# A change to a kernel

A Trainium2 kernel in raw Bass. Each change is traced through the code before it is run; then its result is given, and at the end why.

## The inputs

From the reference program:

~~~python
D_MODEL = 1024
BATCH = 1
SEQ = 1024
DEPTH = 2
DEC_BATCH = 8
DEC_SEQ = 1
PAST_LEN = 1024
PAGE_SIZE = 128
S5_WIDTH = D_MODEL // 2
S5_GROUP = 16
S5_GROUPS = S5_WIDTH // S5_GROUP
S5_STATE = 64
MLSTM_WIDTH = D_MODEL - S5_WIDTH
MLSTM_HEAD_DIM = 128
MLSTM_HEADS = MLSTM_WIDTH // MLSTM_HEAD_DIM
MLSTM_CHUNK = 64
ATT_HEAD_DIM = 128
ATT_HEADS = D_MODEL // ATT_HEAD_DIM
ATT_KV_HEADS = 2
ATT_GROUP = ATT_HEADS // ATT_KV_HEADS
ATT_WIDTH = ATT_HEADS * ATT_HEAD_DIM
IDX_HEADS = 8
IDX_DIM = 64
TOPK_MAX = 256
Q_BLOCK = 128
D_FF = 4 * D_MODEL
EPS = 1e-6
IN0_SIZES = (S5_WIDTH, MLSTM_WIDTH, MLSTM_WIDTH, MLSTM_WIDTH, MLSTM_WIDTH, MLSTM_HEADS, MLSTM_HEADS)
IN1_SIZES = (ATT_WIDTH, ATT_KV_HEADS * ATT_HEAD_DIM, ATT_KV_HEADS * ATT_HEAD_DIM, IDX_HEADS * IDX_DIM, IDX_DIM, IDX_HEADS)
IN0_WIDTH = sum(IN0_SIZES)
IN1_WIDTH = sum(IN1_SIZES)
kernel_name = "hybrid_s5_mlstm_dsa_decoder_step"
~~~

The reference program's inputs, by name, type and shape:

~~~text
x_prompt: float32 [1, 1024, 1024]
x_sample: float32 [8, 1, 1024]
state_s5_re: float32 [8, 32, 64]
state_s5_im: float32 [8, 32, 64]
state_mlstm_c: float32 [8, 4, 128, 128]
state_mlstm_n: float32 [8, 4, 128]
state_mlstm_m: float32 [8, 4]
cache_k: float32 [80, 128, 2, 128]
cache_v: float32 [80, 128, 2, 128]
cache_kidx: float32 [80, 128, 64]
page_table: int32 [8, 8]
norm_mix: float32 [2, 1024]
norm_mlp: float32 [2, 1024]
norm_final: float32 [1024]
w_in0: float32 [1024, 2568]
s5_lam_re: float32 [32, 64]
s5_lam_im: float32 [32, 64]
s5_log_dt: float32 [32]
s5_b_re: float32 [32, 64, 16]
s5_b_im: float32 [32, 64, 16]
s5_c_re: float32 [32, 16, 64]
s5_c_im: float32 [32, 16, 64]
s5_d: float32 [512]
w_glu: float32 [512, 512]
b_glu: float32 [512]
b_igate: float32 [4]
b_fgate: float32 [4]
w_out0: float32 [1024, 1024]
w_in1: float32 [1024, 2120]
w_out1: float32 [1024, 1024]
w_up: float32 [2, 1024, 4096]
w_down: float32 [2, 4096, 1024]
~~~

## The kernel

This version passes the check below. Parts that the changes do not touch are left out, as marked.

~~~python
import math
from contextlib import ExitStack
import concourse.bass as bass
import concourse.mybir as mybir
F32 = mybir.dt.float32
F32R = mybir.dt.float32r
I32 = mybir.dt.int32
ALU = mybir.AluOpType
ACT = mybir.ActivationFunctionType
AX_X = mybir.AxisListType.X
P = 128
D = 1024
KT = D // P
T = 1024
B = 8
N = T + B
CHUNKS = 3
CH = N // CHUNKS
# ... lines 19 to 35 left out
AH = 8
KVH = 2
AG = AH // KVH
# ... lines 39 to 41 left out
PAGE = 128
PAGES = 8
PAST = PAGE * PAGES
SB = B * PAGES
NEG = -1e30
class Signal:
    def __init__(self, ctx, nc, name, stage):
        self.sem = ctx.enter_context(nc.semaphore(name))
        self.stage = stage
        self.counts = []
    def at(self, n):
        return n + sum(count for stage, count in self.counts if stage < self.stage.now)
    def passed(self, n):
        self.counts.append((self.stage.now, n))
# ... lines 56 to 78 left out
class Machine:
    def __init__(self, ctx, nc, ins, outs):
        self.nc, self.ctx = nc, ctx
        self.ins, self.outs = ins, outs
# ... lines 83 to 90 left out
        self.inv_rms = sb("inv_rms", [P, N])
        self.mark = sb("mark", [P, 4])
        self.ident = sb("ident", [P, P])
# ... lines 94 to 106 left out
        self.ps = [self.ps_pair[b // 2][:, (b % 2) * 512:(b % 2) * 512 + 512] for b in range(8)]
        def signal(name):
            return Signal(ctx, nc, name, self.stage)
# ... lines 110 to 129 left out
        self.pe_a = signal("pe_a")
        self.pe_b = signal("pe_b")
        self.pe_c = signal("pe_c")
        self.pe_d = signal("pe_d")
        self.pe_e = signal("pe_e")
        self.act_a = signal("act_a")
# ... lines 136 to 151 left out
        self.dve_b = signal("dve_b")
        self.dve_c = signal("dve_c")
        self.dve_d = signal("dve_d")
        self.dve_e = signal("dve_e")
# ... lines 156 to 178 left out
        self.y_out = [signal(f"y_out{half}") for half in range(2)]
        self.fin_set = signal("fin_set")
        self.gained = signal("gained")
        self.glu_in = [signal(f"glu_in{k}") for k in range(4)]
# ... lines 183 to 188 stand in the diff
        self.tanh_done = signal("tanh_done")
        self.gelu_done = signal("gelu_done")
        self.page_in = [signal(f"page_in{b}") for b in range(B)]
    def block(self):
# ... lines 193 to 292 left out
def token_cols(n):
    return slice(n * CH, (n + 1) * CH)
def phase_load_x(m):
# ... lines 296 to 302 left out
    with nc.Block() as block:
# ... lines 304 to 313 left out
        def _(pool):
            nc.gpsimd.memset(m.ident[:], 0.0)
# ... lines 316 to 318 left out
            nc.gpsimd.affine_select(out=m.ident[:], in_=m.ident[:], compare_op=ALU.not_equal, fill=1.0,
# ... lines 320 to 323 left out
        def _(pe):
            pe.wait_ge(m.consts_set.sem, m.consts_set.at(1))
            for t in range(TB):
# ... lines 327 to 329 left out
                for k in range(KT):
                    last = nc.tensor.transpose(m.ps_pair[t % 3][:, k * P:(k + 1) * P], x_tok[:, t, k * P:(k + 1) * P], m.ident[:])
                last.then_inc(m.pe_a.sem, 1)
            pe.wait_ge(m.dma_c.sem, m.dma_c.at(16))
            for k in range(KT):
                last = nc.tensor.transpose(m.ps[6][:, k * B:(k + 1) * B], x_smp[:, k * P:(k + 1) * P], m.ident[0:B, 0:B])
            pe.wait_ge(m.norm_g.sem, m.norm_g.at(80))
            nc.tensor.transpose(m.ps[7][:, 0:48], m.vec_rows[:], m.ident[0:48, 0:48]).then_inc(m.pe_b.sem, 1)
# ... lines 338 to 354 left out
        def _(dve):
            V = nc.vector
            V.memset(m.inv_rms[:, 0:1], 0.0).then_inc(m.set_free.sem, 2)
            V.memset(m.inv_rms[:, 1:2], 0.0).then_inc(m.unit_done.sem, 2)
            V.memset(m.inv_rms[:, 2:3], 0.0).then_inc(m.w_split.sem, 2)
# ... lines 360 to 392 left out
def split(pool, m, x, hi, lo):
    pieces = [slice(k, k + 2) for k in range(0, KT, 2)]
    one = m.ones[:, 0:x.shape[2]].unsqueeze(1).to_broadcast([P, 2, x.shape[2]])
# ... lines 396 to 399 left out
        last = m.nc.gpsimd.tensor_tensor(parts(lo[:, k]), x[:, k], hi[:, k], ALU.subtract)
# ... lines 401 to 407 left out
def unit_matmuls(pe, m, slot, j, x_hi, x_lo, ready=None):
    banks = [m.ps[3 * slot + c][:, 0:CH] for c in range(CHUNKS)]
    pe.wait_ge(m.w_split.sem, m.w_split.at(2 * j + slot + 1))
    pe.wait_ge(m.set_free.sem, m.set_free.at(2 * j + slot + 1))
    for k in range(KT):
        if ready:
            ready(k)
        last = product_parts(m.nc, banks, m.w_hi[:, slot, k, :], m.w_lo[:, slot, k, :], x_hi[:, k], x_lo[:, k],
# ... lines 416 to 424 left out
def low_tile(dve, m, x_hi, x_lo, gain, k, before=0):
# ... lines 426 to 428 left out
def square_tile(act, m, k, before=0):
    if k >= 3:
        act.wait_ge(m.sq_used.sem, m.sq_used.at(before * (KT - 1) + k - 2))
    m.nc.scalar.activation(m.sq[k % 2] if k else m.inv_rms[:], m.resid[:, k, :], ACT.Square).then_inc(m.sq_done.sem, 1)
def add_square(dve, m, k, before=0):
    dve.wait_ge(m.sq_done.sem, m.sq_done.at(before * KT + k + 1))
    if k:
        dve.drain()
        m.nc.vector.tensor_tensor(m.inv_rms[:], m.inv_rms[:], m.sq[k % 2], ALU.add).then_inc(m.sq_used.sem, 1)
# ... lines 438 to 442 left out
def last_tile_act(act, m, gain):
# ... lines 444 to 447 left out
    m.nc.scalar.activation(m.inv_rms[:], m.inv_rms[:], ACT.Sqrt).then_inc(m.inv_done.sem, 1)
def last_tile_dve(dve, m, gain):
    low_tile(dve, m, m.x_hi, m.x_lo, gain, KT - 1)
    add_square(dve, m, KT - 1)
    for c in range(CHUNKS):
        dve.wait_ge(m.ssq_done.sem, m.ssq_done.at(c + 1))
        ins = m.nc.vector.tensor_scalar(m.inv_rms[:, token_cols(c)], m.ps[6 + c % 2][:, 0:CH], 1.0 / D, EPS, ALU.mult, ALU.add)
# ... lines 455 to 457 left out
    m.nc.vector.reciprocal(m.inv_rms[:], m.inv_rms[:]).then_inc(m.mean_set.sem, 1)
    dve.wait_ge(m.inv_done.sem, m.inv_done.at(1))
def first_units(pe, m):
    nc = m.nc
    tile_ready = norm_ready(pe, m)
    def ready(k):
        if k == KT - 2:
            pe.wait_ge(m.sq_used.sem, m.sq_used.at(KT - 1))
            for c in range(CHUNKS):
                if c == 2:
                    pe.wait_ge(m.mean_part.sem, m.mean_part.at(1))
                nc.tensor.matmul(m.ps[6 + c % 2][:, 0:CH], m.ones[:], m.inv_rms[:, token_cols(c)], start=True, stop=True
# ... lines 470 to 485 left out
        self.at = 0
    def take(self, *shape, parts=P):
        n = math.prod(shape)
        ap = self.flat[0:parts, self.at:self.at + n]
        self.at += n
        assert self.at <= self.flat.shape[1], self.at
        names = "abcd"[:len(shape)]
        spec = " ".join(names)
        return ap if len(shape) == 1 else ap.rearrange(f"p ({spec}) -> p {spec}", **dict(zip(names[1:], shape[1:])))
# ... lines 495 to 503 left out
    at = a.at
# ... lines 505 to 542 left out
    at = {}
# ... lines 544 to 588 left out
def phase_in0(m):
# ... lines 590 to 602 left out
    top, bot = slice(0, GS), slice(GS, P)
# ... lines 604 to 619 left out
    def quad(b):
        return slice(QUAD * b, QUAD * b + QUAD)
    with m.block() as block:
# ... lines 623 to 700 left out
        def _(pe):
# ... lines 702 to 707 left out
            def lam():
                begin("lam", 0)
                pe.wait_ge(m.dma_a.sem, m.dma_a.at(80))
                for part in range(2):
                    last = nc.tensor.transpose(bank("lam", 0)[:, G * part:G * part + G], s.lam_rows[:, part, :],
                                               m.ident[0:G, 0:G])
                last.then_inc(m.side_done.sem, 1)
            def s0():
                begin("s0", 0)
                pe.wait_ge(m.dma_c.sem, m.dma_c.at(48))
                for turned in range(2):
                    for a in range(2):
                        last = nc.tensor.transpose(bank("s0", 0)[:, P * (2 * turned + a):P * (2 * turned + a) + P],
                                                   s.s0_rows[:, a, GS * turned:GS * turned + P], m.ident[:])
                last.then_inc(m.side_done.sem, 1)
            def c(part):
                begin("c", part)
                pe.wait_ge(m.dma_b.sem, m.dma_b.at(64))
                for t in range(4):
                    last = nc.tensor.transpose(bank("c", part)[:, P * t:P * t + P], s.c_rows[:, part, t, :], m.ident[:])
                last.then_inc(m.side_done.sem, 1)
            def et(i):
                begin("et", i)
                pe.wait_ge(m.e_set.sem, m.e_set.at(i + 1))
                for n in range(QUAD):
                    last = nc.tensor.transpose(bank("et", i)[:, P * n:P * n + P], s.e[:, QUAD * i + n], m.ident[:])
# ... lines 734 to 770 left out
            def final(_):
# ... lines 772 to 774 left out
                nc.tensor.transpose(out[0:G, 0:P], s.bp[:, :, NC], m.ident[:])
                for a in range(2):
                    last = nc.tensor.transpose(out[:, P + P * a:2 * P + P * a],
                                               s.sv[:, 4 * a:4 * a + 4, :].rearrange("p b g -> p (b g)"), m.ident[:])
# ... lines 779 to 799 left out
            for step in range(KT):
                last = product_parts(nc, [m.ps[chunk][0:36, 0:CH] for chunk in range(CHUNKS)], m.last_hi[:, step],
# ... lines 802 to 804 left out
        def _(act):
# ... lines 806 to 817 left out
            def load_u():
# ... lines 819 to 821 left out
                for step in range(SC):
                    rows = slice(P - GC * step - GC, P - GC * step)
# ... lines 824 to 826 left out
            def et(i):
                done(act, "et", i)
                nc.scalar.copy(s.et[:, quad(i)].rearrange("p g n -> p (g n)"), bank("et", i)).then_inc(free("et", i), 1)
            def k(half):
                done(act, "k", half)
                nc.scalar.copy(s.kall[:, half * (G // 2):(half + 1) * (G // 2)].rearrange("p g c -> p (g c)"),
                               bank("k", half)[:, 0:G // 2 * GC]).then_inc(free("k", half), 1)
                if half:
                    both_freed(act, "k", 1)
                    act.dma_start(m.k_dram[:, :, 0:(SC - 1) * GC], s.zeros[0:GC].unsqueeze(1).to_broadcast([GC, G, (SC - 1) * GC])
# ... lines 837 to 840 left out
            def m1(i):
                done(act, "m1", i)
                g0, g1 = tri[i]
                nc.scalar.copy(s.bp[:, g0:g1, 1:BW], bank("m1", i)[:, 0:UW * (g1 - g0)].rearrange("p (g n) -> p g n", n=UW)
# ... lines 845 to 849 left out
            def y(i):
                done(act, "y", i)
                g0, g1 = tri[i]
                nc.scalar.copy(s.u[:, g0:g1, 0:YW], bank("y", i)[:, 0:YW * (g1 - g0)].rearrange("p (g n) -> p g n", n=YW)
                               ).then_inc(free("y", i), 1)
                for half in range(2):
                    g = slice(half * (G // 2), (half + 1) * (G // 2))
# ... lines 857 to 862 left out
            def final(_):
                done(act, "fin", 0)
                out = bank("fin", 0)
                nc.scalar.copy(fin[0:G, 0:P], out[0:G, 0:P])
                nc.scalar.copy(fin[:, P:3 * P], out[:, P:3 * P]).then_inc(m.fin_set.sem, 1)
# ... lines 868 to 900 left out
        def _(dve):
# ... lines 902 to 908 left out
            V.tensor_tensor(diag, m.ident[:].unsqueeze(1).to_broadcast([P, TB, P]),
                            root[:, 0:TB].unsqueeze(2).to_broadcast([P, TB, P]), ALU.mult)
            V.tensor_scalar(diag_s, m.ident[0:B, 0:B], root[0:B, TB:TB + 1], None, ALU.mult).then_inc(m.ssq_done.sem, 1)
            dve.wait_ge(m.mean_part.sem, m.mean_part.at(1))
            V.tensor_copy(m.inv_rms[:, 0:512], m.ps[6][:])
            V.tensor_copy(m.inv_rms[:, 512:T], m.ps[7][:]).then_inc(m.evac_a.sem, 1)
            dve.wait_ge(m.mean_part.sem, m.mean_part.at(2))
            V.tensor_copy(m.inv_rms[:, T:N], m.ps[6][:, 0:B]).then_inc(m.evac_a.sem, 1)
            V.drain()
            def evac(u):
# ... lines 919 to 922 left out
                for c in range(CHUNKS):
                    src, r, dst = m.ps[3 * (u % 2) + c][:, 0:CH], m.inv_rms[:, token_cols(c)], out[:, token_cols(c)]
                    if u < 4:
                        w = CH // SC if c < 2 else NC - 2 * (CH // SC)
                        c0 = c * (CH // SC)
                        if c == 2:
                            V.tensor_tensor(out[:, T:N], src[:, SC * w:CH], r[:, SC * w:CH], ALU.mult)
# ... lines 930 to 967 left out
            def powers():
# ... lines 969 to 982 left out
                for n in (1, 2, 4):
                    by = [x.to_broadcast([P, n, G]) for x in part(n, 1)]
# ... lines 985 to 993 left out
            def inputs():
# ... lines 995 to 1016 left out
                cr = s.coef[:, 0, :].unsqueeze(2).to_broadcast([P, G, GC])
# ... lines 1018 to 1307 left out
def phase_ml_front(m):
# ... lines 1309 to 1313 left out
    with m.block() as block:
        @block.sync
        def _(sp):
# ... lines 1317 to 1322 left out
            sp.wait_ge(m.dve_d.sem, m.dve_d.at(1))
# ... lines 1324 to 1374 left out
        def _(dve):
# ... lines 1376 to 1409 left out
            V.memset(s.bias[:, 0:1], 0.0).then_inc(m.dve_d.sem, 1)
# ... lines 1411 to 1471 left out
def phase_ml_chunks(m):
# ... lines 1473 to 1487 left out
    with nc.Block() as block:
        @block.sync
        def _(sp):
# ... lines 1491 to 1498 left out
            for c in range(NMC):
                sp.wait_ge(m.dve_d.sem, m.dve_d.at(c + 1))
                sp.dma_start(m.outs["s_c"][c].rearrange("h k v -> k h v"), s.c_smp[c]).then_inc(m.state_out.sem, 16)
                if c + 4 < NMC:
                    sp.wait_ge(m.dve_e.sem, m.dve_e.at(c + 1))
# ... lines 1504 to 1512 left out
        def _(pe):
            def inputs(c):
# ... lines 1515 to 1530 left out
                if c >= 3:
                    pe.wait_ge(m.dve_e.sem, m.dve_e.at(c - 2))
                for h in range(MH):
                    nc.tensor.transpose(heads(ps_k)[:, h], x[:, 4 + h], m.ident[:])
                if c >= 1:
                    pe.wait_ge(m.dve_d.sem, m.dve_d.at(c))
                for h in range(MH):
                    last = nc.tensor.transpose(heads(ps_v)[:, h], x[:, 8 + h], m.ident[:])
                last.then_inc(m.pe_c.sem, 1)
# ... lines 1540 to 1547 left out
            def sample_norms():
                pe.wait_ge(m.smp_rows.sem, m.smp_rows.at(1))
                nc.tensor.transpose(v_bank[0:B * MH, 0:P], s.nt.rearrange("p b h -> p (b h)"), m.ident[:])
# ... lines 1551 to 1558 left out
            def apply(b):
                pe.wait_ge(m.dve_d.sem, m.dve_d.at(b + 1))
# ... lines 1561 to 1573 left out
            def numbers(c):
# ... lines 1575 to 1586 left out
                last.then_inc(m.pe_e.sem, 1)
            def turn(c):
                pe.wait_ge(m.dve_c.sem, m.dve_c.at(c + 1))
                pe.wait_ge(m.act_c.sem, m.act_c.at(min(c + 3, NMC)))
                if c >= 1:
                    pe.wait_ge(m.dve_e.sem, m.dve_e.at(c))
                for h in range(MH):
                    last = nc.tensor.transpose(heads(ps_k)[:, h], s.h_tok[c % 2][:, h], m.ident[:])
# ... lines 1595 to 1609 left out
            nc.tensor.transpose(ps_a[0:MH, 0:P], s.c_state[NMC % 2][:, :, DH], m.ident[:]).then_inc(m.mean_part.sem, 1)
            turn(NMC - 1)
        @block.scalar
        def _(act):
            for c in range(NMC):
                cols = lambda q, h: s.cols[:, c, q, h:h + 1]
                act.wait_ge(m.pe_a.sem, m.pe_a.at(c + 1))
                if c >= 2:
                    act.wait_ge(m.pe_e.sem, m.pe_e.at(c - 1))
# ... lines 1619 to 1624 left out
                act.wait_ge(m.pe_c.sem, m.pe_c.at(c + 1))
                nc.scalar.copy(s.v_ext[c % 2][:, :, 0:DH], heads(ps_v)).then_inc(m.act_b.sem, 1)
# ... lines 1627 to 1629 left out
                if c == 0:
                    act.wait_ge(m.smp_turned.sem, m.smp_turned.at(2))
                    nc.scalar.copy(s.n_rows[0:B * MH, 1], v_bank[0:B * MH, 0:P]).then_inc(m.act_e.sem, 1)
            act.wait_ge(m.mean_part.sem, m.mean_part.at(1))
            nc.scalar.copy(s.n_rows[0:MH, 0], ps_a[0:MH, 0:P]).then_inc(m.act_e.sem, 1)
        @block.gpsimd
        def _(pool):
            def alone(b):
                nc.gpsimd.tensor_tensor(per_smp(s.k_one[b % 2]), per_smp(s.k_smp), m.ident[0:B, b:b + 1].to_broadcast([B, MH * DH]),
# ... lines 1639 to 1662 left out
        def _(dve):
# ... lines 1664 to 1669 left out
            def advance(c):
                dve.wait_ge(m.pe_d.sem, m.pe_d.at(c + 1))
                if c >= 1:
                    dve.wait_ge(m.pe_e.sem, m.pe_e.at(c))
# ... lines 1674 to 1680 left out
            def divide(c):
                dve.wait_ge(m.pe_e.sem, m.pe_e.at(c + 1))
# ... lines 1683 to 1697 left out
            def gate(c):
                dve.wait_ge(m.turned.sem, m.turned.at(c + 1))
                V.tensor_tensor(m.normed[:, 4:8, c * MC:(c + 1) * MC], heads(ps_k), s.stage[c % 4][:, 12:16], ALU.mult
                                ).then_inc(m.dve_e.sem, 1)
# ... lines 1702 to 1720 left out
            def update(b):
# ... lines 1722 to 1726 left out
                last.then_inc(m.dve_d.sem, 1)
# ... lines 1728 to 1752 left out
    for x in (m.dve_d, m.outer_done, m.key_alone):
# ... lines 1754 to 1758 left out
    for x in (m.pe_a, m.pe_b, m.pe_c, m.pe_d, m.pe_e, m.turned, m.act_a, m.act_b, m.act_c, m.act_d, m.pool_a,
              m.dve_a, m.dve_b, m.dve_c, m.dve_e):
# ... lines 1761 to 1764 left out
def phase_out(m, w_name, layer):
# ... lines 1766 to 1771 left out
    with m.block() as block:
# ... lines 1773 to 1792 left out
        def _(act):
            for k in range(KT):
                nc.scalar.copy(parts(x_hi[:, k]), m.normed[:, k]).then_inc(m.tiles_ready.sem, 1)
# ... lines 1796 to 1819 left out
def add_unit(dve, m, slot, u, tile):
    nc = m.nc
    dve.wait_ge(m.unit_done.sem, m.unit_done.at(u + 1))
    for c in range(CHUNKS):
        x = m.resid[:, bass.ds(tile, 1), token_cols(c)].rearrange("p a n -> p (a n)")
        last = nc.vector.tensor_tensor(x, m.ps[3 * slot + c][:, 0:CH], x, ALU.add)
    last.then_inc(m.set_free.sem, 1)
def phase_mlp(m, layer):
# ... lines 1828 to 1836 left out
    with m.block() as block:
# ... lines 1838 to 1888 left out
        def _(act):
            last_tile_act(act, m, m.g_mlp[layer])
            with act.Fori(0, FF_GROUPS * KT // 2) as i:
                for slot in range(2):
# ... lines 1893 to 1897 left out
                    nc.scalar.copy(parts(x), m.relu[slot]).then_inc(m.act_a.sem, 1)
# ... lines 1899 to 1906 left out
        def _(dve):
# ... lines 1908 to 1913 left out
            def rectify(g, j, slot, first=False):
# ... lines 1915 to 1918 left out
                for c in range(CHUNKS):
                    last = nc.vector.scalar_tensor_tensor(m.relu[slot][:, token_cols(c)], m.ps[3 * slot + c][:, 0:CH], 0.0,
                                                          m.inv_rms[:, token_cols(c)], ALU.max, ALU.mult)
# ... lines 1922 to 1954 left out
def phase_final(m):
# ... lines 1956 to 1959 left out
    m.sq = [m.inv_rms[:], m.tile(m.left, "y_sq", [P, N])[:]]
# ... lines 1961 to 1967 left out
    with m.block() as block:
# ... lines 1969 to 1979 left out
        def _(pe):
            def turn(t):
# ... lines 1982 to 1984 left out
                for k in range(KT):
                    if t == 0:
                        pe.wait_ge(m.gained.sem, m.gained.at(k + 1))
                    last = nc.tensor.transpose(halves(t)[k // 4][:, (k % 4) * P:(k % 4 + 1) * P],
                                               m.resid[:, k, t * P:t * P + rows(t)], m.ident[:])
# ... lines 1990 to 1994 left out
            for t in range(n_out):
                last = nc.tensor.matmul(m.ps[6][0:rows(t), t:t + 1], m.inv_rms[:, t * P:t * P + rows(t)], m.ones[:, 0:1],
# ... lines 1997 to 2035 left out
IN1_QI = (AH + 2 * KVH) * P
# ... lines 2037 to 2039 left out
def l1_tiles(m):
# ... lines 2041 to 2045 left out
    at = 2 * N + KT * (IDIM + IH)
# ... lines 2047 to 2049 left out
    s.keys_t = [c.take(PAGES // 2, PAGE) for _ in range(4)]
# ... lines 2051 to 2054 left out
    s.s_logit = x.take(PAGES, B, AH)
# ... lines 2056 to 2059 left out
    s.q_s = x.take(B, AH)
# ... lines 2061 to 2064 left out
    s.after = x.take(TB)
# ... lines 2066 to 2069 left out
    s.page_score = x.take(PAGE + 1, parts=SB)
# ... lines 2071 to 2073 left out
    s.before = x.take(B, PAGES, parts=SB)
    s.new_logit = x.take(B, AH)
# ... lines 2076 to 2083 left out
    s.mask_t = w.take(B, PAGES)
    s.mask_new = w.take(B)
    s.top = w.take(B, AH)
    s.top_t = w.take(P, parts=B * AH)
    s.top_d = w.take(B * AH, parts=B * AH)
    s.total = w.take(B, AH)
    s.new_p = w.take(B, AH)
    return s
def phase_in1(m):
# ... lines 2093 to 2099 left out
    with m.block() as block:
# ... lines 2101 to 2120 left out
        def _(pe):
# ... lines 2122 to 2126 left out
            for k in range(KT):
                last = product_parts(nc, [m.ps[c][0:M, 0:CH] for c in range(CHUNKS)], m.last_hi[:, k], m.last_lo[:, k],
# ... lines 2129 to 2140 left out
        def _(dve):
            last_tile_dve(dve, m, m.g_mix[1])
            for u in range(units):
                dve.wait_ge(m.unit_done.sem, m.unit_done.at(u + 1))
                for c in range(CHUNKS):
                    last = nc.vector.tensor_tensor(m.proj[:, QIT + u, token_cols(c)], m.ps[3 * (u % 2) + c][:, 0:CH],
                                                   m.inv_rms[:, token_cols(c)], ALU.mult)
                last.then_inc(m.set_free.sem, 1)
            dve.wait_ge(m.pe_a.sem, m.pe_a.at(1))
            for c in range(CHUNKS):
                nc.vector.tensor_tensor(m.proj[0:M, KI, token_cols(c)], m.ps[c][0:M, 0:CH],
                                        m.inv_rms[0:M, token_cols(c)], ALU.mult)
# ... lines 2153 to 2159 left out
def phase_rows(m):
# ... lines 2161 to 2165 left out
    half = TB // 2
    with nc.Block() as block:
        @block.tensor
        def _(pe):
            for t in range(TB + 1):
                n = P if t < TB else B
                last = nc.tensor.transpose(m.ps[t // half][0:n, (t % half) * W:(t % half + 1) * W], x[0:W, KI, t * P:t * P + n],
                                           m.ident[0:W, 0:W])
# ... lines 2174 to 2221 left out
def phase_index(m):
# ... lines 2223 to 2225 left out
    rect, pages, keys_t = s.rect, s.pages, s.keys_t
# ... lines 2227 to 2232 left out
    with nc.Block() as block:
# ... lines 2234 to 2241 left out
        def _(pe):
            def prompt(n):
# ... lines 2244 to 2247 left out
                rows = slice(IDIM * half, IDIM * half + IDIM)
# ... lines 2249 to 2258 left out
            def turn_keys(b):
# ... lines 2260 to 2262 left out
                else:
                    pe.wait_ge(m.dve_d.sem, m.dve_d.at(b))
                for j in range(PAGES // 2):
                    last = nc.tensor.transpose(turned[:, j * PAGE:(j + 1) * PAGE],
                                               pages[b][:, 2 * j:2 * j + 2].rearrange("p j d -> p (j d)"), m.ident[:])
                last.then_inc(m.pe_c.sem, 1)
            def key_logits(b):
                pe.wait_ge(m.dve_d.sem, m.dve_d.at(b + 1))
                for j in range(0, PAGES, 2):
                    at = (b * PAGES + j) * IH
                    last = nc.tensor.matmul(logits[:, at:at + 2 * IH], keys_t[b % 4][:, j // 2],
                                            s.qi_s[:, b].rearrange("p a h -> p (a h)"), start=True, stop=True)
                last.then_inc(m.pe_d.sem, 1)
            for n in range(len(steps)):
# ... lines 2277 to 2283 left out
                if n == turn_at:
                    pe.wait_ge(m.dve_e.sem, m.dve_e.at(1))
                    nc.tensor.transpose(turned[0:SB, 0:PAGE], s.tok_score.rearrange("p b j -> p (b j)"), m.ident[:]
# ... lines 2287 to 2299 left out
        def _(dve):
            V = nc.vector
            by_h = lambda t: t.rearrange("p b h -> p h b")
            V.tensor_tensor(s.w_row, s.w_s.unsqueeze(2).to_broadcast([IH, B, IH]),
                            m.ident[0:IH, 0:IH].unsqueeze(1).to_broadcast([IH, B, IH]), ALU.mult)
            V.tensor_tensor(by_h(s.qk_new), by_h(s.qi_s[0:IDIM, :, 0]),
                            x[0:IDIM, KI, T:N].unsqueeze(1).to_broadcast([IDIM, IH, B]), ALU.mult).then_inc(m.dve_b.sem, 1)
            def weights_and_new():
# ... lines 2308 to 2320 left out
                V.reduce_sum(s.page_score[:, PAGE:PAGE + 1], s.last_val, AX_X)
                V.drain()
                V.tensor_tensor(s.page_score[:, PAGE:PAGE + 1], s.page_score[:, PAGE:PAGE + 1], s.pad, ALU.add)
            def keep_keys(b):
                dve.wait_ge(m.pe_c.sem, m.pe_c.at(b + 1))
                if b >= 4:
                    dve.wait_ge(m.pe_d.sem, m.pe_d.at(b - 3))
                V.tensor_copy(keys_t[b % 4].rearrange("p j k -> p (j k)"), turned).then_inc(m.dve_d.sem, 1)
            def token_scores():
# ... lines 2330 to 2332 left out
                V.tensor_tensor(s.rel, s.rel, s.w_all.unsqueeze(2).to_broadcast([P, B, PAGES, IH]), ALU.mult)
                V.drain()
                V.reduce_sum(s.tok_score.rearrange("p b j -> p (b j)"), s.rel.rearrange("p b j h -> p (b j) h"), AX_X
                             ).then_inc(m.dve_e.sem, 1)
# ... lines 2337 to 2353 left out
            V.tensor_copy(s.page_score[:, 0:PAGE], turned[0:SB, 0:PAGE])
# ... lines 2355 to 2364 left out
    for q in (m.pe_c, m.pe_d, m.dve_d):
        q.passed(B)
    for q in (m.dve_b, m.dve_c, m.dve_e):
# ... lines 2368 to 2371 left out
def phase_topk(m):
    nc = m.nc
    s = m.l1
    r = Carver(m.resid[:])
    sets = [(0, s.page_score, SB)] + [(i, s.score[i], P) for i in range(2, TB)]
    by_act = (3, 4, 5)
    marks = [r.take(x.shape[1]) for _, x, _ in sets]
# ... lines 2379 to 2384 stand in the diff
    tasks = [(b, g) for b in range(B) for g in range(KVH)]
    first_turn = 21
# ... lines 2387 to 2393 stand in the diff
    c = Carver(m.keys[:])
    s.v_tok = c.take(TB, KVH * DH)
    k_rows = c.take(TB, KVH * DH)
    smp = c.take(2 * KVH * DH, parts=B)
    s.q_rows = q_rows
# ... lines 2399 to 2401 left out
    limits = news[:, 256:256 + TB]
    base = news[:, 272:272 + TB].bitcast(I32)
    next_bit = news[:, 288:320].bitcast(I32)
# ... lines 2405 to 2413 left out
    def unit_banks(u):
        at = 3 * (u % 2) if u < Q_UNITS else 0
        return [m.ps[at + c][:, 0:CH] for c in range(CHUNKS)]
# ... lines 2417 to 2421 left out
    with nc.Block() as block:
        @block.sync
        def _(sp):
# ... lines 2425 to 2450 left out
            for back, cols in ((m.dma_a, slice(0, T // 2)), (m.dma_b, slice(T // 2, T))):
                sp.dma_start(q_rows[:, :, cols], m.q_dram[:, :, cols]).then_inc(back.sem, 16)
            sp.wait_ge(m.act_c.sem, m.act_c.at(n_blocks))
            for name, rows, new in (("k", k_rows, smp[:, 0:KVH * DH]), ("v", s.v_tok, smp[:, KVH * DH:])):
                sp.dma_start(m.outs["p_" + name].rearrange("b (t p) h d -> p (b t) (h d)", p=P), rows).then_inc(m.stored.sem, 16)
# ... lines 2456 to 2461 stand in the diff
        def _(pe):
            def unit_step(n):
                u, k = n // KT, n % KT
                if k == 0:
                    pe.wait_ge(m.w_split.sem, m.w_split.at(u + 1))
# ... lines 2467 to 2471 left out
            def turn_keys(t):
# ... lines 2473 to 2480 left out
                    pe.wait_ge(m.act_b.sem, m.act_b.at(t if t <= two_from else t - 1))
                for j in range(PAGES):
                    last = nc.tensor.transpose(turned_of(t)[j // 4][:, (j % 4) * PAGE:(j % 4 + 1) * PAGE],
                                               k_pages[b % 2][:, j, g * DH:(g + 1) * DH], m.ident[:])
                last.then_inc(m.pe_b.sem, 1)
# ... lines 2486 to 2496 stand in the diff
                if t == 0:
                    pe.wait_ge(m.set_free.sem, m.set_free.at(units + 2))
                    pe.wait_ge(m.act_b.sem, m.act_b.at(2 * B))
                if t >= 2:
                    pe.wait_ge(m.act_c.sem, m.act_c.at(t - 1))
                for i, tile in enumerate((KT1, KT1 + 1, VT1, VT1 + 1)):
                    last = nc.tensor.transpose(m.ps[2 * (t % 2) + i // 2][0:n, (i % 2) * P:(i % 2 + 1) * P], m.proj[:, tile, cols],
                                               m.ident[:])
                last.then_inc(m.pe_d.sem, 1)
            group = s.same.rearrange("p b j -> p (b j)")
            for step in range(-1, BITS):
                pe.wait_ge(m.dve_b.sem, m.dve_b.at(step + 2))
                nc.tensor.matmul(counts[0:SB, 0:1], group, s.cnt[0:SB, 0:1], start=True, stop=True).then_inc(m.pe_a.sem, 1)
# ... lines 2510 to 2527 left out
            nc.tensor.matmul(counts[0:SB, 0:1], group, s.cnt[0:SB, 0:1], start=True, stop=True)
            nc.tensor.matmul(counts[0:SB, 1:2], s.before.rearrange("p b j -> p (b j)"), s.cnt[0:SB, 1:2],
# ... lines 2530 to 2532 left out
            pe.wait_ge(m.dve_e.sem, m.dve_e.at(1))
            nc.tensor.transpose(news[:, SB:2 * SB], s.page_score[:, 0:PAGE], m.ident[0:SB, 0:SB])
            nc.tensor.matmul(news[:, 2 * SB:2 * SB + B], m.ones[0:SB, :], s.last_val, start=True, stop=True)
# ... lines 2536 to 2540 left out
                key_logits(t - 1)
            key_logits(2 * B - 1)
            pe.wait_ge(m.dve_d.sem, m.dve_d.at(1))
            nc.tensor.matmul(news[:, 0:SB], m.ones[:], s.new_logit.rearrange("p b h -> p (b h)"), start=True, stop=True
# ... lines 2545 to 2550 stand in the diff
                act.wait_ge(m.pe_b.sem, m.pe_b.at(t + 1))
                if t >= 2:
                    act.wait_ge(m.pe_c.sem, m.pe_c.at(t - 1))
                for half in range(2):
                    last = nc.scalar.copy(keys_t[t % 2][:, 4 * half:4 * half + 4].rearrange("p j k -> p (j k)"), turned_of(t)[half][:])
                last.then_inc(m.act_b.sem, 1)
            for step in range(BITS):
                act.wait_ge(m.dve_a.sem, m.dve_a.at(step + 1))
                for mark, (n, x, rows) in zip(marks, sets):
                    if n in by_act:
                        last = nc.scalar.activation(mark, x, ACT.Sign, bias=s.cand[:, n:n + 1], scale=-1.0,
                                                    accum_out=s.cnt[:, n:n + 1])
                last.then_inc(m.act_a.sem, 1)
                if step >= first_turn:
# ... lines 2565 to 2570 stand in the diff
                for i, dst in enumerate((k_rows[:, t], s.v_tok[:, t]) if t < TB else (smp[:, 0:KVH * DH], smp[:, KVH * DH:])):
                    last = nc.scalar.copy(dst, m.ps[2 * (t % 2) + i][0:n, 0:KVH * DH])
                last.then_inc(m.act_c.sem, 1)
        @block.vector
        def _(dve):
# ... lines 2576 to 2585 left out
            width = lambda i, x: x.shape[1] if i else PAGES * x.shape[1]
            for i, x, n in sets:
                V.memset(s.limit[:, i:i + 1], width(i, x) - TOPK + 0.5)
            V.drain()
            def evict(u):
# ... lines 2591 to 2597 stand in the diff
                for c in range(CHUNKS):
                    last = V.tensor_tensor(dst[:, token_cols(c)], banks[c], m.inv_rms[:, token_cols(c)], ALU.mult)
                last.then_inc(m.set_free.sem, 1)
            def count(i, mark, x, n):
                V.tensor_scalar(mark[0:n], x, s.cand[0:n, i:i + 1], 0.0, ALU.is_lt, ALU.add, accum_out=s.cnt[0:n, i:i + 1])
# ... lines 2603 to 2608 left out
            V.tensor_copy(s.cnt[0:SB, 0:1], counts[0:SB, 0:1])
# ... lines 2610 to 2630 left out
            for step in range(BITS):
# ... lines 2632 to 2635 left out
                if step >= 1:
                    V.tensor_tensor(base, s.cand.bitcast(I32), next_bit[:, k:k + 1].to_broadcast([P, TB]), ALU.bitwise_xor)
# ... lines 2638 to 2643 left out
                V.tensor_tensor(s.keep[0:SB, 0:1], counts[0:SB, 0:1], s.after[0:SB, 0:1], ALU.is_le)
# ... lines 2645 to 2669 left out
                evict(u)
            V.drain()
            for i, x, n in sets:
                w = x.shape[1]
                if i == 4:
# ... lines 2675 to 2681 stand in the diff
                V.tensor_scalar(junk[0:n, 0:w], x, tau, 0.0, ALU.is_gt, ALU.add, accum_out=cnt)
                if i:
                    V.tensor_scalar(equal[0:n, 0:w], x, tau, None, ALU.is_equal)
                    V.drain()
                    V.tensor_scalar(need, cnt, -1.0, float(TOPK), ALU.mult, ALU.add)
                else:
# ... lines 2688 to 2690 left out
                    V.tensor_scalar(need, counts[0:SB, 0:1], -1.0, float(TOPK), ALU.mult, ALU.add)
                    V.drain()
                    V.tensor_tensor(need, need, counts[0:SB, 1:2], ALU.subtract)
# ... lines 2694 to 2699 left out
                V.tensor_scalar(x, rank[0:n, 0:w], -NEG, NEG, ALU.mult, ALU.add)
                V.drain()
                if i == 0:
                    V.tensor_scalar(s.last_val, s.last_row, x[:, PAGE:PAGE + 1], None, ALU.mult).then_inc(m.dve_e.sem, 1)
            dve.wait_ge(m.pe_e.sem, m.pe_e.at(1))
# ... lines 2705 to 2714 stand in the diff
    for q in (m.dve_b, m.pe_a):
# ... lines 2716 to 2722 stand in the diff
    for q in m.page_in:
        q.passed(16 * PAGES)
    for q in m.ring_out:
        q.passed(16 * Q_UNITS // 2)
    units_passed(m, units)
def phase_attend(m):
# ... lines 2729 to 2740 left out
    heads = [(i, h) for i in range(TB) for h in range(AH)]
# ... lines 2742 to 2747 left out
    BH = B * AH
    flat3 = lambda t: t.rearrange("p b h -> p (b h)")
    flat4 = s.s_logit.rearrange("p j b h -> p (j b h)")
    by_j = s.s_logit.rearrange("p j b h -> p j (b h)")
# ... lines 2752 to 2757 left out
    with nc.Block() as block:
        @block.sync
        def _(sp):
            for b in range(B):
                if b == 3:
                    sp.wait_ge(m.stored.sem, m.stored.at(6 * 16))
                for j in range(PAGES):
                    page = sp.value_load(s.table[0:1, b * PAGES + j:b * PAGES + j + 1], min_val=0, max_val=last_page)
                    if j == 0 and b >= 4:
                        sp.wait_ge(m.pe_e.sem, m.pe_e.at(b - 3))
# ... lines 2768 to 2774 left out
        def _(pe):
            def scores(n):
# ... lines 2777 to 2784 left out
                for c in range(0, w, 512):
                    e = min(w, c + 512)
                    last = nc.tensor.matmul(ps_s[n % 2][:, c:e], s.q_rows[:, h, i * P:(i + 1) * P], x[:, KT1 + h // AG, c:e],
                                            start=True, stop=True)
                last.then_inc(m.pe_a.sem, 1)
            def turn_probs(n):
# ... lines 2791 to 2796 left out
                for b in range(i + 1):
                    to, at = (by_dve, b) if b < half else (by_act, b - half)
                    last = nc.tensor.transpose(to[:, at * P:(at + 1) * P], masked[n % 2][:, b * P:(b + 1) * P], m.ident[:])
                last.then_inc(m.pe_b.sem, 1)
            def sample_task(n):
                if n == top_at:
                    pe.wait_ge(m.dve_d.sem, m.dve_d.at(1))
                    nc.tensor.transpose(top_row, flat3(s.top), m.ident[:])
                if n == spread_at:
                    pe.wait_ge(m.dve_d.sem, m.dve_d.at(2))
                    nc.tensor.matmul(top_all, m.ones[0:BH, :], s.top_d, start=True, stop=True)
                if n == sum_at:
                    pe.wait_ge(m.dve_d.sem, m.dve_d.at(4))
                    nc.tensor.matmul(sum_all, m.ones[:], flat3(s.total), start=True, stop=True)
                if n in smp_at:
                    b, g = smp_at[n]
                    pe.wait_ge(m.dve_d.sem, m.dve_d.at(5))
                    pe.wait_ge(m.page_in[b].sem, m.page_in[b].at(16 * PAGES))
                    at = b * AH + g * AG
                    for j in range(PAGES):
                        last = nc.tensor.matmul(o_smp[:, at:at + AG], v_pages[b % 4][j][:, g * DH:(g + 1) * DH],
                                                s.s_logit[:, j, b, g * AG:(g + 1) * AG], start=(j == 0), stop=(j == PAGES - 1))
                    if g == KVH - 1:
                        last.then_inc(m.pe_e.sem, 1)
            def values(n):
                i, h = heads[n]
                g = h // AG
# ... lines 2824 to 2831 left out
                last.then_inc(m.pe_c.sem, 1)
            def turn(n):
# ... lines 2834 to 2836 left out
                nc.tensor.transpose(ps_ot[:, 0:P], o_tok[n % 2], m.ident[:]).then_inc(m.pe_d.sem, 1)
# ... lines 2838 to 2849 left out
        def _(dve):
# ... lines 2851 to 2862 left out
            def copy_t(n):
# ... lines 2864 to 2866 left out
                if n >= 2:
                    dve.wait_ge(m.pe_c.sem, m.pe_c.at(n - 1))
# ... lines 2869 to 2871 left out
            def norm(n):
                a = 4 * (n % 4)
                dve.wait_ge(m.pe_c.sem, m.pe_c.at(n + 1))
# ... lines 2875 to 2881 left out
                if n == spread_at:
                    ins = V.tensor_tensor(flat3(s.top), top_all, flat3(s.new_logit), ALU.max)
# ... lines 2884 to 2889 left out
            def sample_part(n):
                if n == top_at:
                    V.drain()
                    V.tensor_scalar(s.top_d, m.ident[0:BH, 0:BH], s.top_t[:, 0:1], None, ALU.mult).then_inc(m.dve_d.sem, 1)
                if n == spread_at:
                    V.drain()
                    V.tensor_tensor(by_j, by_j, flat3(s.top).unsqueeze(1).to_broadcast([P, PAGES, BH]), ALU.subtract)
                    V.tensor_tensor(s.new_p, s.new_logit, s.top, ALU.subtract).then_inc(m.dve_d.sem, 1)
                if n == add_at:
                    dve.wait_ge(m.act_d.sem, m.act_d.at(1))
                    V.reduce_sum(flat3(s.total), s.s_logit.rearrange("p j b h -> p (b h) j"), AX_X).then_inc(m.dve_d.sem, 1)
                if n == sum_at:
# ... lines 2902 to 2904 left out
                    V.tensor_tensor(by_j, by_j, flat3(s.total).unsqueeze(1).to_broadcast([P, PAGES, BH]), ALU.mult
                                    ).then_inc(m.dve_d.sem, 1)
                    V.tensor_tensor(s.new_p, s.new_p, s.total, ALU.mult)
                    V.drain()
                    for g in range(KVH):
                        part = slice(g * AG, (g + 1) * AG)
                        V.tensor_tensor(s.new_p[:, :, part], s.new_p[:, :, part],
                                        x[:, VT1 + g, T:N].unsqueeze(2).to_broadcast([P, B, AG]), ALU.mult)
# ... lines 2913 to 2915 left out
            V.tensor_reduce(flat3(s.top), s.s_logit.rearrange("p j b h -> p (b h) j"), AX_X, ALU.max).then_inc(m.dve_d.sem, 1)
# ... lines 2917 to 2925 left out
        def _(act):
# ... lines 2927 to 2933 left out
            def copy_t(n):
# ... lines 2935 to 2937 left out
                if n >= 2:
                    act.wait_ge(m.pe_c.sem, m.pe_c.at(n - 1))
                nc.scalar.copy(probs_t[n % 2][:, half:i + 1].rearrange("p a n -> p (a n)"), by_act[:, 0:(i + 1 - half) * P]
                               ).then_inc(m.act_b.sem, 1)
            def out(n):
                i, h = heads[n]
                act.wait_ge(m.pe_d.sem, m.pe_d.at(n + 1))
                nc.scalar.copy(m.normed[:, h, i * P:(i + 1) * P], ps_ot[:, 0:P]).then_inc(m.act_c.sem, 1)
            exps(0)
            exps(1)
            for n in range(n_heads + 2):
# ... lines 2949 to 2954 left out
                if n == exp_at:
                    act.wait_ge(m.dve_d.sem, m.dve_d.at(3))
                    nc.scalar.activation(flat4, flat4, ACT.Exp, scale=scale)
                    nc.scalar.activation(flat3(s.new_p), flat3(s.new_p), ACT.Exp, scale=scale).then_inc(m.act_d.sem, 1)
    for q in (m.pe_a, m.pe_b, m.pe_c, m.pe_d, m.act_a, m.act_b, m.act_c, m.dve_a, m.dve_b, m.dve_c):
        q.passed(n_heads)
    m.pe_e.passed(B)
    m.dve_d.passed(5)
# ... lines 2963 to 2972 left out
def program(nc, ins, outs):
    with ExitStack() as ctx:
# ... lines 2975 to 2979 left out
        m.q_dram = nc.dram_tensor("query_rows", [P, AH, N], F32).ap()
# ... lines 2981 to 3001 left out
    arrays, ins, outs = {}, {}, {}
# ... lines 3003 to 3005 left out
        ins[name] = nc.dram_tensor(f"in_{name}", a.shape, _mybir.dt.from_np(a.dtype), kind="ExternalInput").ap()
# ... lines 3007 to 3011 left out
~~~

## The check

Each version is built for the chip and then run in the instruction-level simulator with its race detector on. The run must end, and the outputs must be finite and agree with the reference within bounds. A version can fail by a data race, a semaphore race, a deadlock, NaN or inf, wrong values, a read of memory that it has not written, or a refusal by the build. The simulator fills memory that was never written with NaN and refuses most reads of bytes that still belong to an earlier tile.

## Change 1, to the kernel above

~~~diff
--- before.py
+++ after.py
@@ -183,6 +183,9 @@
         self.glu_w_in = signal("glu_w_in")
         self.gates_in = signal("gates_in")
         self.states_out = signal("states_out")
+        self.wide_clear = signal("wide_clear")
+        self.logits_out = signal("logits_out")
+        self.logits_turned = signal("logits_turned")
         self.skipped = signal("skipped")
         self.squared = signal("squared")
         self.cubed = signal("cubed")
@@ -2379,6 +2382,11 @@
     junk = r.take(T)
     equal = r.take(T)
     rank = marks[-1]
+    ROWS = B * AH
+    q_wide = r.take(B, 2 * ROWS + AH)
+    task_queries = q_wide.rearrange("p b x -> p (b x)")
+    new_queries = lambda g: q_wide[:, :, g * (ROWS + AG):g * (ROWS + AG) + AG]
+    logit_rows = task_queries[:, 0:4 * PAGE]
     c = Carver(m.keys[:])
     k_pages = [c.take(PAGES, KVH * DH) for _ in range(2)]
     keys_t = [c.take(PAGES, PAGE) for _ in range(2)]
@@ -2387,7 +2395,7 @@
     turned = [m.ps[3:5], m.ps[0:2]]
     two_from = 31 - first_turn + 1
     turned_of = lambda t: turned[(t - two_from) % 2 if t >= two_from else 0]
-    s_bank, counts, news = m.ps[5], m.ps[6], m.ps[7]
+    logit_bank, turned_logits, counts, news = m.ps[5], m.ps[4], m.ps[6], m.ps[7]
     x_hi, x_lo = m.x_hi, m.x_lo
     place_attend(m)
     q_rows = m.hidden[:].rearrange("p k n -> p (k n)")[:, 0:AH * T].rearrange("p (h t) -> p h t", h=AH)
@@ -2456,6 +2464,7 @@
                 sp.dma_start(m.outs["s_" + name].rearrange("b a h d -> (b a) (h d)"), new).then_inc(m.stored.sem, 16)
         @block.gpsimd
         def _(pool):
+            nc.gpsimd.memset(q_wide, 0.0).then_inc(m.wide_clear.sem, 1)
             for u in range(2, units):
                 split_unit(pool, m, u % 2, u // 2)
         @block.tensor
@@ -2486,11 +2495,17 @@
             def key_logits(t):
                 b, g = tasks[t]
                 pe.wait_ge(m.act_b.sem, m.act_b.at(t + 1))
-                for j in range(PAGES):
-                    at = (j * B + b) * AH + g * AG
-                    last = nc.tensor.matmul(s_bank[:, at:at + AG], keys_t[t % 2][:, j], s.q_s[:, b, g * AG:(g + 1) * AG],
-                                            start=True, stop=True)
+                for half in range(2):
+                    last = nc.tensor.matmul(logit_bank[half * ROWS:(half + 1) * ROWS], task_queries[:, t * ROWS:(t + 1) * ROWS],
+                                            keys_t[t % 2][:, 4 * half:4 * half + 4].rearrange("p j k -> p (j k)"),
+                                            start=(t == 0), stop=(t == 2 * B - 1))
                 last.then_inc(m.pe_c.sem, 1)
+            def turn_logits():
+                pe.wait_ge(m.logits_out.sem, m.logits_out.at(1))
+                for j in range(4):
+                    last = nc.tensor.transpose(turned_logits[:, j * P:(j + 1) * P], logit_rows[:, j * PAGE:(j + 1) * PAGE],
+                                               m.ident[:])
+                last.then_inc(m.logits_turned.sem, 1)
             def rows(t):
                 n = P if t < TB else B
                 cols = slice(t * P, t * P + n)
@@ -2545,6 +2560,8 @@
                              ).then_inc(m.pe_e.sem, 1)
             for t in range(n_blocks):
                 rows(t)
+                if t == 1:
+                    turn_logits()
         @block.scalar
         def _(act):
             def copy_keys(t):
@@ -2565,6 +2582,9 @@
                     copy_keys(step - first_turn)
             for t in range(BITS - first_turn, 2 * B):
                 copy_keys(t)
+            act.wait_ge(m.pe_c.sem, m.pe_c.at(2 * B))
+            act.wait_ge(m.dve_d.sem, m.dve_d.at(1))
+            nc.scalar.copy(logit_rows, logit_bank).then_inc(m.logits_out.sem, 1)
             for t in range(n_blocks):
                 n = P if t < TB else B
                 act.wait_ge(m.pe_d.sem, m.pe_d.at(t + 1))
@@ -2591,7 +2611,9 @@
                 dve.wait_ge(m.unit_done.sem, m.unit_done.at(u + 1))
                 banks = unit_banks(u)
                 if u < Q_UNITS:
-                    V.tensor_tensor(s.q_s[:, :, u], banks[2][:, CH - B:CH], m.inv_rms[:, T:N], ALU.mult)
+                    if u == 0:
+                        dve.wait_ge(m.wide_clear.sem, m.wide_clear.at(1))
+                    V.tensor_tensor(new_queries(u // AG)[:, :, u % AG], banks[2][:, CH - B:CH], m.inv_rms[:, T:N], ALU.mult)
                     if u >= 2:
                         dve.wait_ge(m.ring_out[u % 2].sem, m.ring_out[u % 2].at(16 * (u // 2)))
                 dst = m.proj[:, u % 2 if u < Q_UNITS else u - Q_UNITS + 2]
@@ -2675,7 +2697,7 @@
                     evict(units - 1)
                     V.drain()
                     for g in range(KVH):
-                        ins = V.tensor_tensor(s.new_logit[:, :, g * AG:(g + 1) * AG], s.q_s[:, :, g * AG:(g + 1) * AG],
+                        ins = V.tensor_tensor(s.new_logit[:, :, g * AG:(g + 1) * AG], new_queries(g),
                                               m.proj[:, KT1 + g, T:N].unsqueeze(2).to_broadcast([P, B, AG]), ALU.mult)
                     ins.then_inc(m.dve_d.sem, 1)
                 tau, cnt, need = s.tau[0:n, i:i + 1], s.cnt[0:n, i:i + 1], s.need[0:n, i:i + 1]
@@ -2705,10 +2727,12 @@
             V.tensor_copy(s.mask_t.rearrange("p b j -> p (b j)"), news[:, SB:2 * SB])
             V.tensor_copy(s.mask_new, news[:, 2 * SB:2 * SB + B])
             V.tensor_copy(s.new_logit.rearrange("p b h -> p (b h)"), news[:, 0:SB])
-            dve.wait_ge(m.pe_c.sem, m.pe_c.at(2 * B))
+            dve.wait_ge(m.logits_turned.sem, m.logits_turned.at(1))
             V.drain()
-            V.tensor_tensor(s.s_logit, s_bank[:].rearrange("p (j b h) -> p j b h", j=PAGES, b=B),
-                            s.mask_t.rearrange("p b j -> p j b").unsqueeze(3).to_broadcast([P, PAGES, B, AH]), ALU.add)
+            for half in range(2):
+                js = slice(4 * half, 4 * half + 4)
+                V.tensor_tensor(s.s_logit[:, js], turned_logits.rearrange("p (j x b h) -> p x j b h", x=2, b=B, h=AH)[:, half],
+                                s.mask_t.rearrange("p b j -> p j b")[:, js].unsqueeze(3).to_broadcast([P, 4, B, AH]), ALU.add)
             V.tensor_tensor(s.new_logit, s.new_logit, s.mask_new.unsqueeze(2).to_broadcast([P, B, AH]), ALU.add)
     for q in (m.dve_a, m.act_a):
         q.passed(BITS)
@@ -2716,7 +2740,7 @@
         q.passed(BITS + 2)
     for q in (m.pe_b, m.pe_c, m.act_b):
         q.passed(2 * B)
-    for q in (m.dve_d, m.dve_e, m.pe_e):
+    for q in (m.dve_d, m.dve_e, m.pe_e, m.wide_clear, m.logits_out, m.logits_turned):
         q.passed(1)
     for q in (m.pe_d, m.act_c):
         q.passed(n_blocks)
~~~

### Trace

**Step 1. The diff in order.**
- Hunk 1 adds three semaphores: `wide_clear`, `logits_out`, `logits_turned`.
- Hunk 2 carves `q_wide` [128, 8, 136] from `m.resid` and defines the views `task_queries`, `new_queries(g)` and `logit_rows`.
- Hunk 3 renames bank 5 `logit_bank` and names bank 4 `turned_logits`.
- Hunk 4 puts a Pool memset of `q_wide` before the splits.
- Hunk 5 makes `key_logits` accumulate two 64-row products into bank 5, and adds `turn_logits` into bank 4.
- Hunk 6 calls `turn_logits` after `rows(1)`.
- Hunk 7 has ACT copy bank 5 to `logit_rows`, after waits on `pe_c` and `dve_d`.
- Hunks 8 and 9 move the query write and read from `s.q_s` to `new_queries`.
- Hunk 10 has DVE read bank 4 in two halves.
- Hunk 11 adds the new signals to the `passed(1)` list.

**Step 2. Does `q_wide` fit?** `m.resid` holds 8·1032 = 8256 words per partition. `marks` takes 129 for `page_score` plus the widths of the scores of blocks 2 to 7. Those widths are not printed. Causal widths 384 to 1024 sum to 4224. With `junk` and `equal` the total is 129 + 4224 + 2048 = 6401, and 8·136 = 1088 makes 7489. Six widths of 1024 would already have exceeded the buffer at 8321, so the causal widths are the plausible reading. About 767 words remain free, and `take` asserts on overflow.

**Step 3. Do the flat windows select the right queries?** `new_queries(g)[:, b, a]` sits at 136b + 68g + a. Task t = 2b+g reads columns 64t to 64t+63, which start at 128b + 64g. The difference is 8b + 4g + a, which is b·AH + h for h = 4g + a.
- t=0: b=0, g=0, rows 0 to 3.
- t=7: b=3, g=1, base 448, data at 476 to 479, rows 28 to 31.
- t=15: base 960, data at 1020 to 1023, rows 60 to 63.

The difference never exceeds 63, so no query spills into another window. All other columns are zero from the memset.

**Step 4. Is the memset ordered before its readers and overwriters?** Pool issues `nc.gpsimd.memset(q_wide, 0.0).then_inc(m.wide_clear.sem, 1)`. DVE waits `wide_clear.at(1)` at `u == 0`, before its first write, and the later evictions follow on the same queue. The increment is attached to the memset, so it covers all eight cores. PE reads the zeros as well as the queries. The queries come from the same evictions that the old `key_logits` needed in `s.q_s`, and a task's window holds only its own head group. Whatever ordered PE after those evictions therefore orders it after the memset through DVE. The exact PE schedule is in left-out lines.

One point stays open. The memset is the phase's first Pool instruction and touches resid words 6401 to 7488. If an earlier DMA still reads resid and only DVE waits for it in this phase, nothing orders the memset. The spill of resid and its wait are not printed.

**Step 5. Is the accumulation sound?** For each task, lhsT is [128, 64], rhs is [128, 512] and the output is 64 partitions of one 2 KiB bank. `start=(t == 0)` applies to both halves. Would the second start clear the first half's written bits? The Trainium skill's PSUM page says a first matmul clears its bank over only the 32-partition quadrants that it writes. Half 0 writes quadrants 0 and 1; half 1 writes quadrants 2 and 3. The groups are independent. Partition 64 is a legal column-tile start.

Does another matmul write bank 5 between t=0 and t=15? Odd query units use banks 3 to 5. The old code kept logits from t=0 in bank 5 across all 512 columns until the end, so a unit there in between would have destroyed them. Row 8b+h receives one real product and fifteen zeros.

**Step 6. Is `logit_rows` safe to overwrite?** It aliases columns 0 to 511 of the query windows. ACT waits `pe_c.at(2 * B)`, which the final `key_logits` raises, so PE has finished reading. It also waits `dve_d.at(1)`, raised by the g=1 product that reads `new_queries`; the g=0 product precedes it in DVE's FIFO. Both reader groups are closed. The source is filled on all 128 partitions by the two halves.

**Step 7. Bank 4.** `turned_of(15)` has (15−11)%2 = 0, hence banks 3 and 4. ACT copies these in `copy_keys(15)`, ahead of the logits copy on its FIFO queue, and PE waits `logits_out` before transposing into bank 4. `rows` uses banks 2·(t%2) + 0 or 1, so 0 to 3 only. DVE reads bank 4 after `logits_turned`, raised by the last of four transposes. ACT's simultaneous reads are in banks 0 to 3, so there is no collision.

**Step 8. Can the new waits form a cycle?** ACT waits for `pe_c` 16 and `dve_d` 1 before its row copies. PE reaches `key_logits(15)` after `dve_e`, which DVE raises at set 0. DVE raises `dve_d` at set 4 after `evict(units-1)`, whose unit PE has already issued. PE runs `rows(0)` and `rows(1)` without `act_c`, since that wait starts at t ≥ 2. It then blocks on `logits_out`, which ACT can raise. `rows(2)` needs `act_c` 1, which ACT reaches next. DVE's `pe_e` precedes `rows(0)` on PE. The order is acyclic.

**Step 9. Does the final layout match?** Bank 5 row is 64·half + 8b + h and its column is 128jj + k, with page 4·half + jj. After transposition, partition k holds column 128jj + 64·half + 8b + h. The pattern `(j x b h)` with x=2 gives strides 128, 64, 8, 1. Taking `[:, half]` fills `s_logit[:, 4*half:4*half+4]` in j, b, h order. DVE has one PSUM input, and the mask is in SBUF. The drain before it covers `mask_t`.

**Step 10. Counts.** Each new semaphore is raised once and recorded by `passed(1)`. Three more must fit the 256 on the core, of which some are reserved; the full total is not printed, but the listed names suggest room.

**Step 11. Weighing.** Layout, accumulation, bank reuse and waits all close on printed lines. The riskiest printed access is ACT overwriting the query windows, closed by `act.wait_ge(m.pe_c.sem, m.pe_c.at(2 * B))` and the `dve_d` wait. The remaining doubt is the early memset of resid against an unseen spill, which would be a data race. The forecast is a pass.

Verdict before the run: it passes the check (chance of passing: 80 in 100).

### Result

The version passed the check. It also gave the right result on a Trainium2 chip.

## Why change 1 passed

A near version failed with a data race:

~~~text
PsumBankConflict: PSUM bank conflict (core 0): DVE READ(ps3) and the earlier PE WRITE(ps3) both use PSUM bank 7, partitions 0-31, and nothing orders them: the earlier instruction is PE instruction #7945 and engine DVE is only synchronized with PE instructions through #7890.
Prior Instruction I-10498 :  PE Matmult wait:S[dve_b]>=45 out=[dt.float32@ps3_set+912:[[1024, 64], [1, 1]]] in=[dt.float32@small1_set+848:[[2140, 64], [1, 1]], dt.float32@small1_set+1058:[[2140, 64], [1, 64]]] start_tensor_calc=True stop_tensor_calc=True tile_size=(64, 64) tile_position=(0, 0)  update:S[pe_a]++1
[cut]
~~~

From that version to this one (the hunks that bear on the fault; 4 others are left out):

~~~diff
--- before.py
+++ after.py
@@ -2396,6 +2396,5 @@
     two_from = 31 - first_turn + 1
     turned_of = lambda t: turned[(t - two_from) % 2 if t >= two_from else 0]
-    logit_bank, turned_logits, news = m.ps[5:7], m.ps[4], m.ps[7]
-    counts = news[:, 400:402]
+    logit_bank, turned_logits, counts, news = m.ps[5], m.ps[4], m.ps[6], m.ps[7]
     x_hi, x_lo = m.x_hi, m.x_lo
     place_attend(m)
@@ -2498,5 +2497,5 @@
                 pe.wait_ge(m.act_b.sem, m.act_b.at(t + 1))
                 for half in range(2):
-                    last = nc.tensor.matmul(logit_bank[half][0:ROWS], task_queries[:, t * ROWS:(t + 1) * ROWS],
+                    last = nc.tensor.matmul(logit_bank[half * ROWS:(half + 1) * ROWS], task_queries[:, t * ROWS:(t + 1) * ROWS],
                                             keys_t[t % 2][:, 4 * half:4 * half + 4].rearrange("p j k -> p (j k)"),
                                             start=(t == 0), stop=(t == 2 * B - 1))
~~~

The easiest place to break was bank room. Eight pages of 64 logit rows are two 512-column products, while bank 7 (`news`) also holds DVE's scratch (`limits`, `base`, `next_bit`). The passing line puts both halves in one bank, `logit_bank[half * ROWS:(half + 1) * ROWS]`, so `counts` keeps bank 6 as `m.ps[6]`. The PSUM page makes that packing sound: a start clears only the bank's written 32-partition quadrants, and the halves write quadrants 0-1 and 2-3.

The near version gave the logits `m.ps[5:7]` and moved `counts` to `news[:, 400:402]`. Its message shows the PE product at `ps3_set+912`, which is 512 + 400, 64 partitions by one column, raising `pe_a`: the count product. DVE reads bank 7, partitions 0-31, though synchronized only through PE #7890, not #7945. The read is not named; likely it is DVE scratch such as `limits`.

Disjoint columns do not help. By the message and the PSUM page, two engines in one bank and quadrant need an order. The rule is bank by quadrant, not address. With `counts` in bank 6, PE's count products do not touch the scratch bank. The near version on a chip: not run.

The trace in hindsight. One sentence is too strong: step 11 says that layout, accumulation, bank reuse and waits "all close on printed lines", while steps 4 and 8 lean on PE lines that are left out. Step 5 decided it: packing the two accumulating halves into one bank by quadrant is what leaves bank 6 to `counts`. The trace never set `counts` against the DVE scratch in `news`, where the near version broke; in this change both keep the banks that they had, so the trace lost nothing by it. Step 4's doubt about an unseen spill of `m.resid` is settled for the simulated run, as is step 10's semaphore total; step 2's widths were an inference from the fit, and the build accepted them. Step 8 rested partly on left-out PE lines (`evict(units-1)`, "whose unit PE has already issued").

To carry over. When a PSUM result is given another bank, list every operand on that bank, DVE scratch views included, and check that accesses by two engines to one bank and quadrant are ordered, whatever the columns.
